# A change to a kernel

A Trainium2 kernel in raw Bass. Each change is traced through the code before it is run; then its result is given, and at the end why.

## The inputs

From the reference program:

~~~python
D_MODEL = 2048
BATCH = 1
SEQ = 1024
DEPTH = 1
DEC_BATCH = 1
DEC_SEQ = 64
PAST_LEN = 128
CHUNK = 64
D_SSM = D_MODEL // 2
D_ATT = D_MODEL // 2
D_INNER = D_SSM + D_ATT
SSM_GROUP = 16
N_GROUPS = D_SSM // SSM_GROUP
STATE_DIM = 64
HEAD_DIM = 128
N_HEADS = D_ATT // HEAD_DIM
Q_BLOCK = 128
D_PROJ = 2 * D_SSM + 4 * D_ATT + N_HEADS
EPS = 1e-6
F_BIAS_INIT = 3.0
DT_MIN = 0.001
DT_MAX = 0.1
kernel_name = "hymba_s5_fox_streaming_encoder"
~~~

The reference program's inputs, by name, type and shape:

~~~text
x_prompt: float32 [1, 1024, 2048]
x_sample: float32 [1, 64, 2048]
cache_k: float32 [1, 1, 128, 8, 128]
cache_v: float32 [1, 1, 128, 8, 128]
cache_logf: float32 [1, 1, 128, 8]
state_ssm_re: float32 [1, 1, 64, 64]
state_ssm_im: float32 [1, 1, 64, 64]
norm_gain: float32 [1, 2048]
w_in: float32 [1, 2048, 6152]
b_f: float32 [1, 8]
q_norm_gain: float32 [1, 128]
k_norm_gain: float32 [1, 128]
ssm_log_dt: float32 [1, 64]
ssm_a_re: float32 [1, 64, 64]
ssm_a_im: float32 [1, 64, 64]
ssm_b_re: float32 [1, 64, 64, 16]
ssm_b_im: float32 [1, 64, 64, 16]
ssm_c_re: float32 [1, 64, 16, 64]
ssm_c_im: float32 [1, 64, 16, 64]
ssm_d: float32 [1, 64, 16]
w_glu: float32 [1, 1024, 1024]
b_glu: float32 [1, 1024]
ssm_out_norm: float32 [1, 1024]
att_out_norm: float32 [1, 1024]
w_out: float32 [1, 2048, 2048]
~~~

## The kernel

This version passes the check below. Parts that the changes do not touch are left out, as marked.

~~~python
import math
from contextlib import ExitStack
import concourse.bass as bass
import concourse.mybir as mybir
D_MODEL, SEQ, DEC, PAST = 2048, 1024, 64, 128
D_SSM = D_ATT = 1024
NH, HD = 8, 128
NG, GC, NP = 64, 16, 64
D_PROJ = 2 * D_SSM + 4 * D_ATT + NH
EPS = 1e-6
P = 128
TOK = SEQ + DEC
KT = D_MODEL // P
TT = SEQ // P + 1
# ... lines 15 to 19 left out
RAW, SPL = 4, 4
PIECE = 2
# ... lines 22 to 24 left out
CT = SEQ + PAST + DEC
PKW = NPR * 4 + 4 * 4 * GC + 1
# ... lines 27 to 32 stand in the diff
                 norm_gain, w_in, b_f, q_norm_gain, k_norm_gain, ssm_log_dt, ssm_a_re, ssm_a_im,
                 ssm_b_re, ssm_b_im, ssm_c_re, ssm_c_im, ssm_d, w_glu, b_glu,
                 ssm_out_norm, att_out_norm, w_out,
                 y_prompt, y_sample, k_prompt, v_prompt, logf_prompt, hre_prompt, him_prompt,
                 k_sample, v_sample, logf_sample, hre_sample, him_sample):
    f32, r32, bf16, i32 = mybir.dt.float32, mybir.dt.float32r, mybir.dt.bfloat16, mybir.dt.int32
    ALU, ACT, AX = mybir.AluOpType, mybir.ActivationFunctionType, mybir.AxisListType
    ds = bass.ds
    V, S, G, T = nc.vector, nc.scalar, nc.gpsimd, nc.tensor
    ctx = ExitStack()
    sems, phase = {}, [0]
    def sem(name):
        if name not in sems:
            sems[name] = nc.alloc_semaphore(name=f"{name}_{phase[0]}")
        return sems[name]
    def stand(eng, name):
        eng.sem_inc(sem("stand_" + name), 1)
    def pool_of(stack):
        def sb(name, shape, dt=f32):
            return stack.enter_context(nc.sbuf_tensor(name, shape, dt))
# ... lines 53 to 60 left out
        def then(self, ins):
            self.eng.wait_ge(self.sem, self.step(ins))
# ... lines 63 to 82 left out
    w_out_v = w_out[0].rearrange("(k p) n -> p k n", p=P)
    with ctx:
        sb = pool_of(ctx)
        ident = sb("ident", [P, P])
        maskb = sb("maskb", [P, P], bf16)
        ones = sb("ones", [P, 1])
        delta = sb("delta", [P, GC])
        vec = sb("vec", [P, 34])
# ... lines 91 to 96 stand in the diff
        TB = ctx.enter_context(nc.psum_tensor("TB", [P, 5 * 512], f32))
        def group(bank, b, p=slice(0, P)):
            return bank[p, 512 * b:512 * b + COLS[b][1]]
        def cols(a, b):
            return a[:, COLS[b][0]:COLS[b][0] + COLS[b][1]]
        def halves(bank, a, p=slice(0, P)):
            return ((bank[p, 0:1024].rearrange("p (b c) -> p b c", b=2)[:, :, 0:CW],
                     a[:, 0:2 * CW].rearrange("p (b c) -> p b c", b=2)), (group(bank, 2, p), cols(a, 2)))
        class Weights:
# ... lines 106 to 113 left out
            def load(self, eng, m, s, col, k, view=None, apart=False):
                eng.wait_ge(self.lo, self.base + m + 1)
                if apart:
                    stand(eng, "load")
                eng.dma_start(wraw[:, s % RAW], (self.view if view is None else view)[:, k:k + PIECE, ds(col, P)]).then_inc(self.w_in[s % RAW], 16)
            def split_hi(self, m, s, loads):
                S.wait_ge(self.w_in[s % RAW], 16 * (self.turns + loads))
                S.wait_ge(self.mm, self.base + m + 1)
                S.copy(whi[:, s % SPL], wraw[:, s % RAW]).then_inc(self.hi, 1)
            def split_lo(self, m, s):
                V.wait_ge(self.hi, self.base + m + 1)
                V.tensor_tensor(wlo[:, s % SPL], wraw[:, s % RAW], whi[:, s % SPL].bitcast(f32),
                                ALU.subtract).then_inc(self.lo, 1)
# ... lines 127 to 142 left out
            def multiplied(self, m):
                return self.base + m + 1 + SPL
# ... lines 145 to 152 left out
        XH, XL = sb("XH", [P, KT, TOK], r32), sb("XL", [P, KT, TOK], r32)
# ... lines 154 to 215 left out
        def state_space(st):
# ... lines 217 to 245 left out
            HP = KT // PIECE
# ... lines 247 to 296 left out
                def load(j, s):
                    col = j * P + (P if s < HP else D_SSM)
                    W.load(sp, number(j, s), s, col, PIECE * (s % HP))
# ... lines 300 to 963 left out
                            def free(b):
                                pe.wait_ge(e["ga"], 5 * j + 1 + b)
                                if b == 1:
                                    pe.wait_ge(e["gd"], j + 1)
                        elif s == HP:
                            def free(b):
                                if b == 1:
                                    pe.wait_ge(e["gd"], j + 2)
                                else:
                                    pe.wait_ge(e["ga"], 5 * j + 4 + b // 2)
# ... lines 974 to 1014 left out
        def attention(st, W, past):
# ... lines 1016 to 1030 stand in the diff
            CK, CV, KPT = sbp("CK", [PAST, P]), sbp("CV", [PAST, P]), sbp("KPT", [P, PAST])
            qg, bf = sbp("qg", [P, 1]), sbp("bf", [NH, 1])
            mx, md, nmx, rsum, rrec = (sbp(n, [P, 1]) for n in ("mx", "md", "nmx", "rsum", "rrec"))
            DM = sbp("DM", [P, P])
            NPC = 4 * KT // PIECE
            NR = 9
# ... lines 1037 to 1054 left out
            KG = D_SSM // P
            GP = KG // PIECE
            ZH, ZL = XH[:, 0:KG], XL[:, 0:KG]
            YH, YL = XH, XL
# ... lines 1059 to 1082 stand in the diff
            S_AT = (0, 3, 5, 7, 10, 13, 16, 21, 24)
# ... lines 1084 to 1086 left out
            SQ_AT = {8: (0, QR), 19: (1, KR)}
# ... lines 1088 to 1091 left out
            QN_AT, KN_AT, YSQ_AT, KT_AT, VT_AT = 18, 27, 29, 29, 31
# ... lines 1093 to 1101 stand in the diff
                return ROWS[at.index(s)], at.index(s)
            def state_space_over(eng):
                eng.wait_ge(past["zg_out"], 16 * 8)
                eng.wait_ge(past["zs_out"], 16 * 8)
                eng.wait_ge(past["fin_out"], 64 * 8)
                eng.wait_ge(gate_out, 48)
            def sync(sp, state_space):
# ... lines 1109 to 1122 left out
                def load_ya(k):
                    sp.wait_ge(W.mm, W.multiplied(GLU0 - NPC // 4 + (KG + k) // PIECE))
                    sp.wait_ge(e["y_out"], 16 * (k + 1))
                    sp.dma_start(raw(XL[:, KG + k]), ya_s[k * P:(k + 1) * P, :]).then_inc(yain[k], 16)
                def load_ys(k):
# ... lines 1128 to 1135 stand in the diff
                        load_z(k)
                def load_gate(n):
                    if n == 0:
                        sp.wait_ge(e["v_mm"], NH)
                        sp.wait_ge(e["k_out"], 32 * NH)
                    else:
                        sp.wait_ge(e["yg"], stands["yg"] + n)
                    sp.dma_start(ZG[:], zg_s[n * P:(n + 1) * P, :]).then_inc(e["zs_in"], 16)
                    sp.dma_start(ZS, zs_s[n * P:(n + 1) * P, :]).then_inc(e["zs_in"], 16)
                AHEAD = RAW + SPL
                for s in range(RAW, KG * GP):
                    glu_piece(s)
                    if s - RAW < KG - 1:
# ... lines 1149 to 1173 stand in the diff
                pool.dma_start(fl[:], fg_s[NH:2 * NH, :]).then_inc(e["g_in"], 16)
# ... lines 1175 to 1219 left out
                def finish_glu(n):
                    pool.wait_ge(e["yg"], stands["yg"] + n + 1)
                    pool.dma_start(ys_s[n * P:(n + 1) * P, :], SG[:]).then_inc(e["ys_out"], 16)
                for n in range(KG):
                    if n:
# ... lines 1225 to 1262 stand in the diff
                    o.then(S.activation(tabs[:], epsc[:], func))
                def square_glu(n):
                    act.wait_ge(e["yg"], stands["yg"] + n + 1)
                    if n:
                        act.wait_ge(e["sqs"], stands["sqs"] + n)
                    if n == KG - 1:
                        act.wait_ge(e["sqa"], NH)
                    S.activation(QG[:], SG[:], ACT.Square).then_inc(e["sqg"], 1)
# ... lines 1271 to 1280 left out
                def split_ys(k):
                    if k < KG - 1:
                        act.wait_ge(ysin[k], 48)
                        S.activation(YH[:, k], raw(XL[:, k]), ACT.Copy, scale=vec[:, 16 + k:17 + k]).then_inc(f["yshi"], 1)
                    else:
# ... lines 1286 to 1291 stand in the diff
                        if last and s in Z_AT:
                            for k in Z_AT[s]:
                                split_z(k)
                        if not gemm and s % GP == GP - 1:
# ... lines 1296 to 1325 left out
                        if gemm:
                            m = s + SPL
                            W.split_hi(h * NPC + m, m, h * (NPC // RAW) + m // RAW + 1)
                            if not att:
                                tail(s)
                                if s == 6:
                                    state_space_over(act)
                                    S.copy(onesr[:], ones[:].to_broadcast([P, P])).then_inc(e["or"], 1)
                            if not att and s == 8:
                                act.wait_ge(e["g_d"], 2)
                                S.activation(fe[:], fl[:], ACT.Exp).then_inc(e["g_a"], 1)
# ... lines 1337 to 1343 stand in the diff
                            w = RT_AT[s]
                            table(ACT.Sqrt)
                            act.wait_ge(e["ss_mm"], 2 * h + w + 1)
                            S.activation(SQ[:, 0:SEQ], TB[:, 0:SEQ], ACT.Sqrt, bias=epsc[:], scale=1.0 / HD)
                            S.activation(SQ[:, SEQ:TOK], TB[:, 3 * 512:3 * 512 + DEC], ACT.Sqrt, bias=epsc[:],
                                         scale=1.0 / HD).then_inc(e["rt"], 1)
# ... lines 1350 to 1384 left out
                        if gemm and s == KT_AT:
                            act.wait_ge(e["k_mm"], h + 1)
                            act.wait_ge(e["k_out"], 32 * h)
                            S.copy(KO[:, 0:4], TB[:, 0:512].rearrange("p (m d) -> p m d", m=4))
                            S.copy(KO[0:DEC, TT - 1], TB[0:DEC, 4 * 512:4 * 512 + P]).then_inc(e["k_act"], 1)
                        if not gemm and s in YA_AT:
# ... lines 1391 to 1396 stand in the diff
                            act.wait_ge(e["v_mm"], h + 1)
                            act.wait_ge(e["v_out"], 32 * h)
                            S.copy(VT[:, 0:4], TB[:, 1024:1536].rearrange("p (m d) -> p m d", m=4))
                            S.copy(VT[0:DEC, TT - 1], TB[0:DEC, 4 * 512:4 * 512 + P]).then_inc(e["v_act"], 1)
# ... lines 1401 to 1407 left out
                part(None, False, True, NH - 1)
# ... lines 1409 to 1437 stand in the diff
                    dve.wait_ge(e["sig"], stands["sig"] + 3 * n + 3)
# ... lines 1439 to 1441 left out
                    V.scalar_tensor_tensor(SG[:], SG[:], 0.5, ZS, ALU.mult, ALU.mult).then_inc(e["yg"], 1)
                def gates(s):
# ... lines 1444 to 1454 left out
                    if s == 12:
# ... lines 1456 to 1461 left out
                        V.tensor_tensor_scan(cum0, one8, fx[:, 0:SEQ], 0.0, ALU.mult, ALU.add).then_inc(e["g_cum"], 1)
                    if s == 13:
                        dve.wait_ge(e["g_cum"], 3)
                        V.tensor_tensor_scan(cum1, one8[:, 0:PAST + DEC], lfs, 0.0, ALU.mult, ALU.add).then_inc(e["g_cum"], 1)
# ... lines 1466 to 1471 stand in the diff
                        dve.wait_ge(e["sqs"], stands["sqs"] + n)
                        V.tensor_tensor(SQS[:], SQS[:], QG[:], ALU.add).then_inc(e["sqs"], 1)
                    else:
                        dve.wait_ge(e["sqa"], NH - 1)
                        V.tensor_copy(SQS[:], QG[:]).then_inc(e["sqs"], 1)
                def rest_z(k):
                    dve.wait_ge(e["zhi"], stands["zhi"] + k + 1)
                    V.tensor_tensor(ZL[:, k], raw(XL[:, k]), ZH[:, k].bitcast(f32), ALU.subtract).then_inc(e["zlo"], 1)
                def rest_ya(k):
                    dve.wait_ge(f["yahi"], stands["yahi"] + k + 1)
# ... lines 1482 to 1488 stand in the diff
                    last = isinstance(h, int) and h == NH - 1
                    for s in range(NPC):
                        if last and s in Z_AT:
# ... lines 1492 to 1501 left out
                        if gemm:
                            m = s + SPL
                            W.split_lo(h * NPC + m, m)
                            if not att:
                                tail(s)
                                if s == 6:
                                    state_space_over(dve)
                                    V.tensor_scalar(qg[:], vec[:, 32:33], HD ** -0.5, None, ALU.mult).then_inc(e["qg"], 1)
                                    V.tensor_scalar(vec[:, 8:16], vec[:, 8:16], 0.5, None, ALU.mult).then_inc(e["qg"], 1)
# ... lines 1511 to 1517 stand in the diff
                        if att and s in O_AT:
                            i, p = row_at(s, O_AT)
                            n = keys(i)[1]
                            dve.wait_ge(e["o_mm"], NR * ha + p + 1)
# ... lines 1522 to 1561 left out
                        for w in range(2):
                            for x, at in enumerate(REC_AT[w]):
                                if gemm and at == s:
                                    if x == 0:
                                        dve.wait_ge(e["rt"], 2 * h + w + 1)
                                    a = SQ[:, RW * x:RW * (x + 1)]
# ... lines 1568 to 1573 stand in the diff
                            V.scalar_tensor_tensor(KN[:], KR[:], vec[:, 33:34], SQ[:], ALU.mult, ALU.mult).then_inc(e["kn"], 1)
                        if gemm and s == KT_AT:
# ... lines 1576 to 1589 left out
                def scales(w):
                    dve.wait_ge(f["ss"], stands["ss"] + 2 - w)
                    sums = TB[:, 4 * 512 + TT * w:4 * 512 + TT * (w + 1)]
                    ms, rt, rr, tmp = (rm[:, i, w] for i in range(4))
                    V.tensor_scalar(ms, sums, 1.0 / D_SSM, EPS, ALU.mult, ALU.add).then_inc(f["ms"], 1)
                    dve.wait_ge(f["rt"], stands["rt"] + 2 - w)
                    o.then(V.reciprocal(rr, rt))
# ... lines 1597 to 1679 stand in the diff
                        if gemm:
                            def free(b):
# ... lines 1682 to 1692 left out
                        else:
                            def free(b):
                                if s == 0:
                                    pe.wait_ge(e["ga"], 9 * NH - 2 + b)
                                else:
                                    pe.wait_ge(e["sig"], stands["sig"] + s // GP * 3 - 2 + b)
# ... lines 1699 to 1810 left out
                def sums(w):
                    if w:
                        pe.wait_ge(e["sqa"], NH)
                        pe.wait_ge(e["y"], NR * NH)
# ... lines 1815 to 1895 stand in the diff
        with ExitStack() as st:
            second = attention(st, ring, past)
            with nc.Block() as block:
                @block.sync
                def _(sp):
# ... lines 1901 to 1905 left out
                def _(act):
# ... lines 1907 to 1911 left out
                def _(dve):
# ... lines 1913 to 1951 left out
~~~

## The check

Each version is built for the chip and then run in the instruction-level simulator with its race detector on. The run must end, and the outputs must be finite and agree with the reference within bounds. A version can fail by a data race, a semaphore race, a deadlock, NaN or inf, wrong values, a read of memory that it has not written, or a refusal by the build. The simulator fills memory that was never written with NaN and refuses most reads of bytes that still belong to an earlier tile.

## Change 1, to the kernel above

~~~diff
--- before.py
+++ after.py
@@ -27,6 +27,8 @@
 CW = 384
 COLS = ((0, CW), (CW, CW), (2 * CW, TOK - 2 * CW))
 YB = 6
+NW = 512
+ORING = 6
 MAGIC = 12582912.0
 NEG = -1e30
 def build_kernel(nc, x_prompt, x_sample, cache_k, cache_v, cache_logf, state_ssm_re, state_ssm_im,
@@ -91,6 +93,9 @@
         epsc = sb("epsc", [P, 1])
         tabs = sb("tabs", [P, 1])
         wraw = sb("wraw", [P, RAW, PIECE, P])
+        with ExitStack() as over:
+            over.enter_context(nc.sbuf_tensor("wlo_under", [P, SPL, PIECE, P], f32))
+            wlof = over.enter_context(nc.sbuf_tensor("wlof", [P, SPL, PIECE, P], f32))
         whi = sb("whi", [P, SPL, PIECE, P], r32)
         wlo = sb("wlo", [P, SPL, PIECE, P], r32)
         GB = ctx.enter_context(nc.psum_tensor("GB", [P, 3 * 512], f32))
@@ -1016,15 +1021,28 @@
             sbp = pool_of(st)
             with ExitStack() as over:
                 SQL = over.enter_context(nc.sbuf_tensor("SQL", [P, TOK], r32))
+            with ExitStack() as over:
+                YSS = over.enter_context(nc.sbuf_tensor("YSS", [P, KT // 2, P], r32))
             SQ, SQA = sbp("SQ", [P, TOK]), sbp("SQA", [P, TOK])
+            with ExitStack() as over:
+                XO = over.enter_context(nc.sbuf_tensor("XO", [P, TT - 1, NW], f32))
             QR, KR = (sbp(n, [P, TOK]) for n in ("QR", "KR"))
             with ExitStack() as over:
                 SQH = over.enter_context(nc.sbuf_tensor("SQH", [P, TOK], r32))
-            VR, ZR = (sbp(n, [P, TOK]) for n in ("VR", "ZR"))
+            VR = sbp("VR", [P, TOK])
+            KO = sbp("KO", [P, TT, P])
+            with ExitStack() as over:
+                YSA = over.enter_context(nc.sbuf_tensor("YSA", [P, KT // 2, P], r32))
+            ZR = sbp("ZR", [P, TOK])
             onesr = sbp("onesr", [P, P], r32)
+            with ExitStack() as over:
+                over.enter_context(nc.sbuf_tensor("OLO_under", [P, ORING, NW], f32))
+                OLF = over.enter_context(nc.sbuf_tensor("OLF", [P, ORING, NW], f32))
+            with ExitStack() as over:
+                OHI = over.enter_context(nc.sbuf_tensor("OHI", [P, ORING, NW], r32))
+                OLO = over.enter_context(nc.sbuf_tensor("OLO", [P, ORING, NW], r32))
             QN, KN = sbp("QN", [P, TOK]), sbp("KN", [P, TOK])
             VT = sbp("VT", [P, TT, P])
-            KO = sbp("KO", [P, TT, P])
             NCB = sbp("NCB", [P, CT])
             PR = sbp("PR", [P, SEQ])
             PT = sbp("PT", [P, SEQ])
@@ -1059,24 +1077,41 @@
             SG, QG, ZG, ZS = QR, KR, VR, KO[:].rearrange("p m d -> p (m d)")[:, 0:TOK]
             SQS = SQ
             RB = (SQS, SQA)
-            rm = NCB[:, 0:8 * TT].rearrange("p (i w m) -> p i w m", i=4, w=2)
-            OT = (VR, KR)
-            TM = ZR
-            XO = (VT, KO)
-            NCH = D_MODEL // P
-            HPC = KG // PIECE
-            NPO = 2 * HPC
+            rm = CK[:, 0:8 * TT].rearrange("p (i w m) -> p i w m", i=4, w=2)
+            NQ = 2 * D_MODEL // NW
+            NA = TT
+            OUT0 = NH * NPC + KG * GP
             GLU0 = NH * NPC
-            OUT0 = GLU0 + KG * GP
             zin, ysin = ld_x[:KG], ld_x[:KG - 1]
             yain = [free_sem(f"yain{k}") for k in range(KG - 1)]
-            onames = ("yahi", "yalo", "yshi", "yslo", "ss", "ms", "rt", "rr", "rs", "bc_mm", "bc", "ea", "sa", "es", "ot", "t_mm", "add")
+            onames = ("yahi", "yalo", "yshi", "yslo", "ss", "ms", "rt", "rs", "hi", "lo", "freed", "acc", "tmp", "ev", "yst")
             f = {n: free_sem(n) for n in onames}
-            f.update((n, sem("out_" + n)) for n in ("x_in0", "x_in1", "o_out0", "o_out1", "end_mm", "end_out"))
-            def out_piece(n, s):
-                return OUT0 + n * NPO + s
-            def out_k(s):
-                return KG + PIECE * s if s < HPC else PIECE * (s - HPC)
+            f.update((n, sem("out_" + n)) for n in ("x_in0", "x_in1", "o_out0", "o_out1", "end_out"))
+            def out_slot(c):
+                i = c % KG
+                if i < ORING:
+                    return OHI[:, i], OLO[:, i], OLF[:, i]
+                half = slice(2 * (i - ORING), 2 * (i - ORING) + 2)
+                return tuple(a[:, half].rearrange("p a b c -> p (a b c)") for a in (whi, wlo, wlof))
+            def out_k(c):
+                return c % KG + (KG if c // KG % 2 == 0 else 0)
+            def out_loaded(eng, c):
+                eng.wait_ge(W.w_in[c % RAW], 16 * (W.turns + OUT0 // RAW + c // RAW + 1))
+            def out_bank(a, p=slice(0, P)):
+                b = a % 8
+                return GB[p, 512 * b:512 * (b + 1)] if b < 3 else TB[p, 512 * (b - 3):512 * (b - 2)]
+            def residual_of(t):
+                if t == 4:
+                    return wraw[0:DEC, 0:2].rearrange("p a b c -> p (a b c)")
+                return XO[:, t if t < 4 else t - 1]
+            def rows_of(a, t, j):
+                prompt, sample = a
+                n = slice(j * NW, (j + 1) * NW)
+                if t == 4:
+                    return sample[0][:, n]
+                m = t if t < 4 else t - 1
+                return prompt[0, m * P:(m + 1) * P, n]
+            TMP = wraw[0:DEC, 2:4].rearrange("p a b c -> p (a b c)")
             def raw(slot):
                 return slot.bitcast(f32)
             ROWS = (0, 1, 2, 8, 3, 4, 5, 6, 7)
@@ -1093,9 +1128,8 @@
             RW = TOK // REC
             Z_AT = {26: (0, 1), 27: (2, 3), 28: (4, 5), 30: (6, 7)}
             YA_AT = {1: 0, 9: 1, 14: 2, 17: 3, 20: 4, 22: 5, 25: 6, 29: 7}
-            YS_AT = {0: (0, 1), 2: (2, 3), 3: (4, 5), 4: (6, 7)}
-            SUM_AT, SCALE_AT, BC_AT = {0: 1, 4: 0}, {1: 1, 5: 0}, {5: 1, 7: 0}
-            TR_AT, BC_AT_ATT = 2, 5
+            OUT_AT = {30: (0, 1), 31: (2,)}
+            SUM_AT = {1: 1, 4: 0}
             def keys(i):
                 return (P * (i + 1), P) if i < NR - 1 else (PAST + DEC, DEC)
             def row_at(s, at):
@@ -1128,8 +1162,21 @@
                     sp.wait_ge(W.mm, W.multiplied(OUT0 - GP + k // PIECE))
                     sp.wait_ge(e["ys_out"], 16 * (k + 1))
                     sp.dma_start(raw(XL[:, k]), ys_s[k * P:(k + 1) * P, :]).then_inc(ysin[k], 16)
-                def out_load(n, s):
-                    W.load(sp, out_piece(n, s), s, n * P, out_k(s), w_out_v, apart=s == HPC)
+                def out_load(c):
+                    q, i = divmod(c, KG)
+                    if c >= RAW:
+                        sp.wait_ge(f["lo"], stands["lo"] + c - RAW + 1)
+                    if q == 0:
+                        if i < ORING:
+                            sp.wait_ge(e["o_mm"], NR * NH)
+                        else:
+                            sp.wait_ge(W.mm, W.multiplied(OUT0 - 1))
+                    elif i < KG - 1:
+                        sp.wait_ge(f["freed"], stands["freed"] + (KG - 1) * (q - 1) + i + 1)
+                    else:
+                        sp.wait_ge(f["acc"], stands["acc"] + NA * q)
+                    n = q // 2 * NW
+                    sp.dma_start(out_slot(c)[2], w_out_v[:, out_k(c), n:n + NW]).then_inc(W.w_in[c % RAW], 16)
                 for s in range(RAW):
                     glu_piece(s)
                     for k in range(PIECE * s, PIECE * (s + 1)):
@@ -1149,25 +1196,21 @@
                         load_ya(s - RAW)
                     if s >= AHEAD and (s - AHEAD) % GP == 0:
                         load_gate((s - AHEAD) // GP)
-                for s in range(NPO):
-                    out_load(0, s)
-                    if s % GP == 0 and s // GP < AHEAD // GP:
-                        load_gate(KG - AHEAD // GP + s // GP)
-                    if s >= HPC:
-                        for k in range(PIECE * (s - HPC), min(PIECE * (s - HPC + 1), KG - 1)):
-                            load_ys(k)
-                with sp.Fori(1, NCH) as n:
-                    for s in range(NPO):
-                        out_load(n, s)
-                stand(sp, "load")
-                c = (NCH - 1) * P
-                for i in range(2):
-                    sp.wait_ge(f["add"], stands["add"] + 2 * (NCH - 1) + i + 1)
-                    sp.dma_start(y_prompt[0].rearrange("(m p) n -> p m n", p=P)[:, 4 * i:4 * i + 4, c:c + P], XO[1][:, 4 * i:4 * i + 4]
-                                 ).then_inc(f["end_out"], 16)
-                sp.wait_ge(f["add"], stands["add"] + 2 * (NCH - 1) + 3)
-                sp.dma_start(y_sample[0][:, c:c + P], XO[1][0:DEC, TT - 1]).then_inc(f["end_out"], 16)
-                sp.wait_ge(f["end_out"], 48)
+                load_gate(KG - 2)
+                for c in range(2):
+                    out_load(c)
+                load_gate(KG - 1)
+                for c in range(2, KG):
+                    out_load(c)
+                for k in range(KG - 1):
+                    load_ys(k)
+                for c in range(KG, NQ * KG):
+                    out_load(c)
+                j = NQ // 2 - 1
+                for t in range(NA):
+                    sp.wait_ge(f["ev"], stands["ev"] + NA * (NQ - 1) + t + 1)
+                    sp.dma_start(rows_of((y_prompt, y_sample), t, j), residual_of(t)).then_inc(f["end_out"], 16)
+                sp.wait_ge(f["end_out"], 16 * NA)
             def gpsimd(pool):
                 state_space_over(pool)
                 pool.dma_start(fx[:], fg_s[0:NH, :]).then_inc(e["g_in"], 16)
@@ -1225,38 +1268,37 @@
                         finish_glu(n - 1)
                 part(None, False, True, NH - 1)
                 pool.wait_ge(e["v_out"], 32 * NH)
-                def residual(n, b, turn):
-                    if turn is not None:
-                        pool.wait_ge(f[f"o_out{b}"], 32 * turn)
-                        stand(pool, "pool")
-                    pool.dma_start(XO[b][:, 0:TT - 1], x_prompt[0].rearrange("(m p) n -> p m n", p=P)[:, :, ds(n * P, P)]
-                                   ).then_inc(f[f"x_in{b}"], 16)
-                    pool.dma_start(XO[b][0:DEC, TT - 1], x_sample[0][:, ds(n * P, P)]).then_inc(f[f"x_in{b}"], 16)
-                def join(n, b):
-                    if isinstance(n, int) and n == 0:
-                        pool.wait_ge(f["sa"], stands["sa"] + 1)
-                    pool.wait_ge(f["es"], stands["es"] + 2 * n + 2)
-                    stand(pool, "pool")
-                    G.tensor_tensor(OT[b][:], OT[b][:], TM[:], ALU.add).then_inc(f["ot"], 1)
-                def store(n, b):
-                    pool.wait_ge(f["add"], stands["add"] + 2 * n + 2)
-                    stand(pool, "pool")
-                    pool.dma_start(y_prompt[0].rearrange("(m p) n -> p m n", p=P)[:, :, ds(n * P, P)], XO[b][:, 0:TT - 1]
-                                   ).then_inc(f[f"o_out{b}"], 16)
-                    pool.dma_start(y_sample[0][:, ds(n * P, P)], XO[b][0:DEC, TT - 1]).then_inc(f[f"o_out{b}"], 16)
-                residual(0, 0, None)
-                pool.wait_ge(e["yg"], stands["yg"] + KG)
+                SETS = (range(5), range(5, NA))
+                def residual(j, b):
+                    if j:
+                        pool.wait_ge(f[f"o_out{b}"], 16 * len(SETS[b]) * j)
+                    for t in SETS[b]:
+                        pool.dma_start(residual_of(t), rows_of((x_prompt, x_sample), t, j)).then_inc(f[f"x_in{b}"], 16)
+                def store(j, b):
+                    for t in SETS[b]:
+                        pool.wait_ge(f["ev"], stands["ev"] + NA * (2 * j + 1) + t + 1)
+                        pool.dma_start(rows_of((y_prompt, y_sample), t, j), residual_of(t)).then_inc(f[f"o_out{b}"], 16)
+                def sample_tile(dst, k):
+                    for src, c in ((YH, 0), (YL, DEC)):
+                        G.tensor_copy(dst[:, :, c:c + DEC], src[:, k:k + KG, SEQ:TOK]).then_inc(f["yst"], 1)
+                pool.wait_ge(e["ysq"], NH)
+                pool.wait_ge(f["yalo"], stands["yalo"] + KG)
+                sample_tile(YSA, KG)
+                pool.wait_ge(f["yslo"], stands["yslo"] + 1)
+                pool.wait_ge(e["sqs"], stands["sqs"] + KG)
                 pool.wait_ge(e["k_out"], 32 * NH)
-                residual(1, 1, None)
-                join(0, 0)
-                with pool.Fori(0, NCH // 2 - 1) as i:
+                pool.wait_ge(W.mm, W.multiplied(OUT0 - 1))
+                for b in range(2):
+                    residual(0, b)
+                pool.wait_ge(f["ss"], stands["ss"] + 2)
+                pool.wait_ge(f["yslo"], stands["yslo"] + KG)
+                sample_tile(YSS, 0)
+                for j in range(NQ // 2 - 1):
                     for b in range(2):
-                        store(2 * i + b, b)
-                        residual(2 * i + b + 2, b, i + 1)
-                        join(2 * i + b + 1, 1 - b)
-                store(NCH - 2, 0)
+                        store(j, b)
+                        residual(j + 1, b)
                 for b in range(2):
-                    pool.wait_ge(f[f"o_out{b}"], 32 * (NCH // 2 - b))
+                    pool.wait_ge(f[f"o_out{b}"], 16 * len(SETS[b]) * (NQ // 2 - 1))
             def scalar(act, tail):
                 o = Order(act, "act_tables")
                 def table(func):
@@ -1286,6 +1328,10 @@
                         act.wait_ge(e["yg"], stands["yg"] + KG)
                         act.wait_ge(W.mm, W.multiplied(OUT0 - 1))
                         S.activation(YH[:, k], SG[:], ACT.Copy, scale=vec[:, 16 + k:17 + k]).then_inc(f["yshi"], 1)
+                def out_hi(c):
+                    out_loaded(act, c)
+                    hi, _, src = out_slot(c)
+                    S.copy(hi, src).then_inc(f["hi"], 1)
                 def part(h, gemm, att, ha):
                     last = isinstance(h, int) and h == NH - 1
                     for s in range(NPC):
@@ -1337,7 +1383,7 @@
                             if not att and s == 9:
                                 act.wait_ge(e["g_d"], 3)
                                 S.activation(fe[:], fe[:], ACT.Ln).then_inc(e["g_a"], 1)
-                        else:
+                        elif s + SPL < KG * GP:
                             m = NH * NPC + s + SPL
                             W.split_hi(m, m, m // RAW + 1)
                         if gemm and s in RT_AT:
@@ -1391,6 +1437,9 @@
                             split_ya(YA_AT[s])
                         if not gemm and s % GP == 0 and s:
                             square_glu(s // GP - 1)
+                        if not gemm and s in OUT_AT:
+                            for c in OUT_AT[s]:
+                                out_hi(c)
                         if gemm and s == NPC - 2:
                             table(ACT.Silu)
                         if gemm and s == VT_AT:
@@ -1409,29 +1458,29 @@
                 def root(w):
                     act.wait_ge(f["ms"], stands["ms"] + 2 - w)
                     S.activation(rm[:, 1, w], rm[:, 0, w], ACT.Sqrt).then_inc(f["rt"], 1)
-                def spread(w):
-                    act.wait_ge(f["bc_mm"], stands["bc_mm"] + 2 - w)
-                    for b in range(3):
-                        S.copy(cols(RB[w], b), group(GB, b)).then_inc(f["bc"], 1)
-                def out_chunk(n):
-                    first = isinstance(n, int) and n == 0
-                    for s in range(NPO):
-                        m = out_piece(n, s + SPL)
-                        if not (isinstance(n, int) and n == NCH - 1 and s + SPL >= NPO):
-                            W.split_hi(m, s + SPL, (OUT0 + s + SPL) // RAW + n * (NPO // RAW) + 1)
-                        if first and s in YS_AT:
-                            for k in YS_AT[s]:
-                                split_ys(k)
-                        if first and s in SCALE_AT:
-                            root(SCALE_AT[s])
-                            if SCALE_AT[s]:
-                                square_glu(KG - 1)
-                        if first and s in BC_AT:
-                            spread(BC_AT[s])
-                out_chunk(0)
-                with act.Fori(1, NCH - 1) as n:
-                    out_chunk(n)
-                out_chunk(NCH - 1)
+                for c in (3, 4):
+                    out_hi(c)
+                square_glu(KG - 1)
+                split_ys(KG - 1)
+                out_hi(5)
+                root(1)
+                for c in (6, 7):
+                    out_hi(c)
+                root(0)
+                for k in range(KG - 1):
+                    split_ys(k)
+                def take_low(q):
+                    act.wait_ge(f["acc"], stands["acc"] + NA * q + 5)
+                    if q:
+                        act.wait_ge(f["ev"], stands["ev"] + NA * (q - 1) + 5)
+                    else:
+                        act.wait_ge(W.mm, W.multiplied(OUT0 - 1))
+                    S.copy(TMP, out_bank(NA * q + 4, slice(DEC, P))).then_inc(f["tmp"], 1)
+                for q in range(NQ):
+                    take_low(q)
+                    if q + 1 < NQ:
+                        for c in range(KG * (q + 1), KG * (q + 2)):
+                            out_hi(c)
             def vector(dve, tail):
                 o = Order(dve, "dve_att")
                 def gate_glu(n):
@@ -1466,6 +1515,10 @@
                         V.tensor_scalar(cum0, cum0, -1.0, None, ALU.mult).then_inc(e["g_neg"], 1)
                         dve.wait_ge(e["g_cum"], 4)
                         V.tensor_scalar(cum1, cum1, -1.0, None, ALU.mult).then_inc(e["g_neg"], 1)
+                def out_lo(c):
+                    dve.wait_ge(f["hi"], stands["hi"] + c + 1)
+                    hi, lo, src = out_slot(c)
+                    V.tensor_tensor(lo, src, hi.bitcast(f32), ALU.subtract).then_inc(f["lo"], 1)
                 def add_squares(n):
                     dve.wait_ge(e["sqg"], stands["sqg"] + n + 1)
                     if n:
@@ -1482,7 +1535,7 @@
                     V.scalar_tensor_tensor(YL[:, KG + k], raw(XL[:, KG + k]) if k < KG - 1 else ZR[:], vec[:, 24 + k:25 + k],
                                            YH[:, KG + k].bitcast(f32), ALU.mult, ALU.subtract).then_inc(f["yalo"], 1)
                 def rest_ys(k):
-                    dve.wait_ge(f["yshi"], stands["yshi"] + k + 1)
+                    dve.wait_ge(f["yshi"], stands["yshi"] + (k + 1) % KG + 1)
                     V.scalar_tensor_tensor(YL[:, k], raw(XL[:, k]) if k < KG - 1 else SG[:], vec[:, 16 + k:17 + k],
                                            YH[:, k].bitcast(f32), ALU.mult, ALU.subtract).then_inc(f["yslo"], 1)
                 def part(h, gemm, att, ha):
@@ -1511,7 +1564,7 @@
                                     dve.wait_ge(e["qg"], 2)
                             if not att:
                                 gates(s)
-                        else:
+                        elif s + SPL < KG * GP:
                             W.split_lo(NH * NPC + s + SPL, s + SPL)
                         if not gemm and s % GP == 1 and s > 1:
                             add_squares(s // GP - 1)
@@ -1568,6 +1621,9 @@
                                     o.then(V.reciprocal(a, a))
                         if not gemm and s in YA_AT:
                             rest_ya(YA_AT[s])
+                        if not gemm and s in OUT_AT:
+                            for c in OUT_AT[s]:
+                                out_lo(c)
                         if gemm and s == QN_AT:
                             V.scalar_tensor_tensor(QR[:], QR[:], qg[:], SQ[:], ALU.mult, ALU.mult).then_inc(e["qn_r"], 1)
                         if gemm and s == KN_AT:
@@ -1597,83 +1653,45 @@
                     o.then(V.tensor_tensor(tmp, rr, rr, ALU.mult))
                     o.then(V.scalar_tensor_tensor(tmp, tmp, -0.5, ms, ALU.mult, ALU.mult))
                     V.scalar_tensor_tensor(rr, tmp, 1.5, rr, ALU.add, ALU.mult).then_inc(f["rs"], 1)
-                def take_att(n, b):
-                    dve.wait_ge(W.mm, W.multiplied(out_piece(n, HPC - 1)))
-                    for (src, dst), (_, r) in zip(halves(GB, OT[b]), halves(GB, RB[1])):
-                        if isinstance(n, int) and n == 0:
-                            V.tensor_copy(dst, src).then_inc(f["ea"], 1)
-                        else:
-                            V.tensor_tensor(dst, src, r, ALU.mult).then_inc(f["ea"], 1)
-                def scale_att(b):
-                    dve.wait_ge(f["bc"], stands["bc"] + 3)
-                    dve.wait_ge(f["ea"], stands["ea"] + 2)
-                    V.tensor_tensor(OT[b][:], OT[b][:], RB[1][:], ALU.mult).then_inc(f["sa"], 1)
-                def take_ssm(n, b):
-                    dve.wait_ge(W.mm, W.multiplied(out_piece(n, NPO - 1)))
-                    if isinstance(n, int) and n == 0:
-                        dve.wait_ge(f["bc"], stands["bc"] + 6)
+                def take(q, t):
+                    a, j, w = NA * q + t, q // 2, 1 - q % 2
+                    n = DEC if t == 4 else P
+                    m = (t, TT - 1, t - 1)[(t > 3) + (t > 4)]
+                    x, scale = residual_of(t), rm[0:n, 2, w, m:m + 1]
+                    dve.wait_ge(f["acc"], stands["acc"] + a + 1)
+                    dve.wait_ge(f["rs"], stands["rs"] + 2)
+                    if w:
+                        b = t > 4
+                        dve.wait_ge(f[f"x_in{int(b)}"], 16 * (4 if b else 5) * (j + 1))
                     else:
-                        dve.wait_ge(f["ot"], stands["ot"] + n)
-                        stand(dve, "dve")
-                    for (src, dst), (_, r) in zip(halves(TB, TM), halves(TB, RB[0])):
-                        V.tensor_tensor(dst, src, r, ALU.mult).then_inc(f["es"], 1)
-                def add_residual(n, b, turn):
-                    dve.wait_ge(f["t_mm"], stands["t_mm"] + n + 1)
-                    dve.wait_ge(f[f"x_in{b}"], 32 * turn)
-                    stand(dve, "dve")
-                    V.tensor_tensor(XO[b][0:DEC, TT - 1], XO[b][0:DEC, TT - 1], TB[0:DEC, 2 * 512:2 * 512 + P],
-                                    ALU.add).then_inc(f["add"], 1)
-                    V.tensor_tensor(XO[b][:, 0:TT - 1], XO[b][:, 0:TT - 1],
-                                    TB[:, 3 * 512:5 * 512].rearrange("p (m n) -> p m n", n=P), ALU.add).then_inc(f["add"], 1)
-                def end_ssm(n, b):
-                    for g in range(3):
-                        if g < 2:
-                            dve.wait_ge(f["end_mm"], g + 1)
-                        else:
-                            dve.wait_ge(W.mm, W.multiplied(out_piece(n, NPO - 1)))
-                        if g == 0:
-                            dve.wait_ge(f["ot"], stands["ot"] + n)
-                        V.tensor_tensor(cols(TM, g), group(TB, g), cols(RB[0], g), ALU.mult).then_inc(f["es"], 1)
-                        dve.wait_ge(f["es"], stands["es"] + 2 * n + g + 1)
-                        V.tensor_tensor(cols(OT[b], g), cols(OT[b], g), cols(TM, g), ALU.add).then_inc(f["ot"], 1)
-                def end_residual(n, b, turn):
-                    dve.wait_ge(f[f"x_in{b}"], 32 * turn)
-                    for i in range(2):
-                        dve.wait_ge(f["t_mm"], stands["t_mm"] + n + i + 2)
-                        V.tensor_tensor(XO[b][:, 4 * i:4 * i + 4], XO[b][:, 4 * i:4 * i + 4],
-                                        TB[:, (3 + i) * 512:(4 + i) * 512].rearrange("p (m n) -> p m n", n=P), ALU.add).then_inc(f["add"], 1)
-                    V.tensor_tensor(XO[b][0:DEC, TT - 1], XO[b][0:DEC, TT - 1], TB[0:DEC, 2 * 512:2 * 512 + P],
-                                    ALU.add).then_inc(f["add"], 1)
+                        dve.wait_ge(f["ev"], stands["ev"] + a - NA + 1)
+                    if t == 4:
+                        dve.wait_ge(f["tmp"], stands["tmp"] + q + 1)
+                        o.then(V.scalar_tensor_tensor(x, TMP, scale, x, ALU.mult, ALU.add))
+                    V.scalar_tensor_tensor(x, out_bank(a, slice(0, n)), scale, x, ALU.mult, ALU.add).then_inc(f["ev"], 1)
                 gate_glu(KG - 1)
-                def out_chunk(n, b, turn):
-                    first = isinstance(n, int) and n == 0
-                    for s in range(NPO):
-                        if s == HPC - 1:
-                            take_att(n, b)
-                        if s == NPO - 1:
-                            if isinstance(n, int) and n == NCH - 1:
-                                end_ssm(n, b)
-                            else:
-                                take_ssm(n, b)
-                        if not (isinstance(n, int) and n == NCH - 1 and s + SPL >= NPO):
-                            W.split_lo(out_piece(n, s + SPL), s + SPL)
-                        if first and s in YS_AT:
-                            for k in YS_AT[s]:
-                                rest_ys(k)
-                        if first and s in SCALE_AT:
-                            scales(SCALE_AT[s])
-                            if SCALE_AT[s]:
-                                add_squares(KG - 1)
-                        if first and s == BC_AT_ATT + 1:
-                            scale_att(b)
-                        if not first and s == TR_AT:
-                            add_residual(n - 1, 1 - b, turn)
-                out_chunk(0, 0, 0)
-                with dve.Fori(0, NCH // 2 - 1) as i:
-                    out_chunk(2 * i + 1, 1, i + 1)
-                    out_chunk(2 * i + 2, 0, i + 1)
-                out_chunk(NCH - 1, 1, NCH // 2)
-                end_residual(NCH - 1, 1, NCH // 2)
+                for c in (3, 4):
+                    out_lo(c)
+                add_squares(KG - 1)
+                rest_ys(KG - 1)
+                out_lo(5)
+                scales(1)
+                for c in (6, 7):
+                    out_lo(c)
+                scales(0)
+                for k in range(KG - 1):
+                    rest_ys(k)
+                for q in range(NQ):
+                    for t in range(5):
+                        take(q, t)
+                    if q + 1 < NQ:
+                        for c in range(KG * (q + 1), KG * (q + 1) + 6):
+                            out_lo(c)
+                    for t in range(5, NA):
+                        take(q, t)
+                    if q + 1 < NQ:
+                        for c in range(KG * (q + 1) + 6, KG * (q + 2)):
+                            out_lo(c)
             def tensor(pe, tail):
                 def part(h, gemm, att, ha):
                     for s in range(NPC):
@@ -1815,81 +1833,55 @@
                     else:
                         pe.wait_ge(e["sqs"], stands["sqs"] + KG)
                     for m in range(TT):
-                        c = min(m * P, TOK - P)
-                        ins = T.matmul(TB[:, 4 * 512 + TT * w + m:4 * 512 + TT * w + m + 1], RB[w][:, c:c + P],
-                                       ones[:], start=True, stop=True)
-                    ins.then_inc(f["ss"], 1)
-                def broadcast(w):
-                    pe.wait_ge(f["rs"], stands["rs"] + 2 - w)
-                    pe.wait_ge(f["ea"], stands["ea"] + 2)
-                    if w == 0:
-                        pe.wait_ge(f["bc"], stands["bc"] + 3)
-                    for m in range(TT):
-                        p = slice(0, P) if m < TT - 1 else slice(P - DEC, P)
-                        n = min(P, TOK - m * P)
-                        c = 512 * (m // 3) + m % 3 * P
-                        ins = T.matmul(GB[:, c:c + n], rm[p, 2, w, m:m + 1].to_broadcast([n, P]), ident[p, p],
-                                       start=True, stop=True)
-                    ins.then_inc(f["bc_mm"], 1)
-                def transposes(n, b):
-                    pe.wait_ge(f["ot"], stands["ot"] + n + 1)
-                    if not isinstance(n, int) or n:
-                        pe.wait_ge(f["add"], stands["add"] + 2 * n)
-                    pe.wait_ge(f["es"], stands["es"] + 2 * n + 2)
-                    stand(pe, "pe")
-                    T.transpose(TB[0:DEC, 2 * 512:2 * 512 + P], OT[b][:, SEQ:TOK], ident[:])
-                    for m in range(TT - 1):
-                        ins = T.transpose(TB[:, 3 * 512 + m * P:3 * 512 + (m + 1) * P], OT[b][:, m * P:(m + 1) * P], ident[:])
-                    ins.then_inc(f["t_mm"], 1)
-                def end_transposes(n, b):
-                    pe.wait_ge(f["add"], stands["add"] + 2 * n)
-                    for g in range(3):
-                        pe.wait_ge(f["ot"], stands["ot"] + n + g + 1)
-                        for m in range(3 * g, 3 * g + 3):
-                            if m < TT - 1:
-                                ins = T.transpose(TB[:, 3 * 512 + m * P:3 * 512 + (m + 1) * P], OT[b][:, m * P:(m + 1) * P], ident[:])
-                            else:
-                                ins = T.transpose(TB[0:DEC, 2 * 512:2 * 512 + P], OT[b][:, SEQ:TOK], ident[:])
-                        ins.then_inc(f["t_mm"], 1)
-                def out_chunk(n, b):
-                    first = isinstance(n, int) and n == 0
-                    for s in range(NPO):
-                        free = None
-                        if s == 0:
-                            def free(i):
-                                if first:
-                                    pe.wait_ge(e["sig"], stands["sig"] + 3 * KG - 2 + i)
-                                else:
-                                    pe.wait_ge(f["ea"], stands["ea"] + 2 * n - (i < 2))
-                                    pe.wait_ge(f["bc"], stands["bc"] + 6)
-                        elif s == HPC:
-                            def free(i):
-                                if first:
-                                    pe.wait_ge(e["y"], NR * NH)
-                                else:
-                                    pe.wait_ge(f["es"], stands["es"] + 2 * n - (i < 2))
-                                    if i == 2:
-                                        pe.wait_ge(f["add"], stands["add"] + 2 * n - 1)
-                        if first:
-                            if s < HPC:
-                                pe.wait_ge(f["yalo"], stands["yalo"] + PIECE * (s + 1))
-                            else:
-                                pe.wait_ge(f["yslo"], stands["yslo"] + PIECE * (s - HPC + 1))
-                        W.multiply(out_piece(n, s), s, out_k(s), s % HPC == 0, s % HPC == HPC - 1, free=free,
-                                   bank=GB if s < HPC else TB,
-                                   signal=f["end_mm"] if isinstance(n, int) and n == NCH - 1 and s == NPO - 1 else None)
-                        if first and s in SUM_AT:
-                            sums(SUM_AT[s])
-                        if first and s in BC_AT:
-                            broadcast(BC_AT[s])
-                        if not first and s == TR_AT:
-                            transposes(n - 1, 1 - b)
-                out_chunk(0, 0)
-                with pe.Fori(0, NCH // 2 - 1) as i:
-                    out_chunk(2 * i + 1, 1)
-                    out_chunk(2 * i + 2, 0)
-                out_chunk(NCH - 1, 1)
-                end_transposes(NCH - 1, 1)
+                        c, d = min(m * P, TOK - P), 4 * 512 + TT * w + m
+                        T.matmul(TB[:, d:d + 1], RB[w][:, c:c + P], ones[:], start=True, stop=True)
+                    T.matmul(TB[0:DEC, d:d + 1], RB[w][:, SEQ:TOK], ones[:], start=True, stop=True).then_inc(f["ss"], 1)
+                def accumulator_free(a):
+                    if a >= 8:
+                        pe.wait_ge(f["ev"], stands["ev"] + a - 7)
+                    elif a < 3:
+                        pe.wait_ge(e["sig"], stands["sig"] + 3 * KG - 2 + a)
+                    else:
+                        pe.wait_ge(e["y"], NR * NH)
+                        if a == 7:
+                            pe.wait_ge(f["ms"], stands["ms"] + 2)
+                def block(q, i, t):
+                    c, a = KG * q + i, NA * q + t
+                    k = out_k(c)
+                    hi, lo, _ = out_slot(c)
+                    first, last = i == 0, i == KG - 1
+                    if first:
+                        accumulator_free(a)
+                    bank = out_bank(a)
+                    if t == 4:
+                        T.matmul(bank, (YSA if q % 2 == 0 else YSS)[:, i], hi, start=first, stop=False)
+                        ins = T.matmul(out_bank(a, slice(0, DEC)), YH[:, k, SEQ:TOK], lo, start=False, stop=last)
+                    else:
+                        m = t if t < 4 else t - 1
+                        x = slice(m * P, (m + 1) * P)
+                        T.matmul(bank, YH[:, k, x], hi, start=first, stop=False)
+                        T.matmul(bank, YL[:, k, x], hi, start=False, stop=False)
+                        ins = T.matmul(bank, YH[:, k, x], lo, start=False, stop=last)
+                    if last:
+                        ins.then_inc(f["acc"], 1)
+                    elif t == NA - 1:
+                        ins.then_inc(f["freed"], 1)
+                for q in range(NQ):
+                    for i in range(KG):
+                        pe.wait_ge(f["lo"], stands["lo"] + KG * q + i + 1)
+                        if q == 0:
+                            pe.wait_ge(f["yalo"], stands["yalo"] + i + 1)
+                        if q == 1 and i == 0:
+                            pe.wait_ge(f["yslo"], stands["yslo"] + KG)
+                        for t in range(5):
+                            if t == 4 and i == 0 and q < 2:
+                                pe.wait_ge(f["yst"], stands["yst"] + 2 * q + 2)
+                            block(q, i, t)
+                        if q == 0 and i in SUM_AT:
+                            sums(SUM_AT[i])
+                    for i in range(KG):
+                        for t in range(5, NA):
+                            block(q, i, t)
             return sync, scalar, vector, gpsimd, tensor
         with ExitStack() as st:
             ring, past, first = state_space(st)
~~~

### Trace

1. The diff in order.
- Top: constants `NW`, `ORING`; f32 alias `wlof` at `wlo`'s address.
- Attention allocations: `KO` moved before `ZR`; aliases `YSS` (on `SQ`), `XO` (from `QR`), `YSA` (on `ZR`), `OLF`/`OLO` and `OHI` (from `QN`).
- `rm` moves from `NCB` to `CK`. New helpers `out_slot`, `out_bank`, `residual_of`. Semaphores `hi`, `lo`, `freed`, `acc`, `tmp`, `ev`, `yst` replace the old set.
- Sync: `out_load(c)` for 64 chunks, `load_gate` order, final stores.
- Pool: `residual`, `store`, `sample_tile`.
- ACT: `out_hi`, `take_low`, new tail order.
- DVE: `out_lo`, `take`, new tail order around `scales`.
- PE: `sums` with an extra matmul, `block`, `accumulator_free`; the broadcast and the transposes go.

2. Aliases in bytes. `wlo_under` sits on `whi`, so `wlof` sits on `wlo`; the load lands in the low slot, `hi` is rounded from it and `lo` overwrites it in place, after `hi`. `XO` is 8*512*4 = 16384; `QR`+`KR`+`VR` = 13056, so it ends 3328 bytes into `KO` (4608). `YSA` and `YSS` take 4096 of 4352. From `QN`: `QN`, `KN` end at 8704, `VT` at 13312, `NCB` at 18176, `PR` at 22272, `PT` at 26368. `OHI` is 0 to 12288 and `OLO`/`OLF` 12288 to 24576. `rm` in `CK` needs 72 of 128 columns and lies past this. The extents fit.

3. Load counts. NPC = 32, GP = 4, OUT0 = 256+32 = 288, and 288/4 = 72 turns per `w_in`. `out_loaded` for c = 0 wants 72+1 turns and for c = 63 wants 72+15+1. The guards `s + SPL < KG * GP` drop the old prefetch splits, so counts agree. Slot reuse: c = 8 waits `freed` 1, c = 14 waits 7, c = 15 waits `acc` 9; c = 63 waits `acc` 63, the end of q = 6. These close.

4. Could the main loop deadlock? q = 0: a = 8 reuses bank 0 and waits `ev` 1, from `take(0,0)`. q = 1, t = 4: a = 13 waits `ev` 6, which is `take(0,5)`; DVE reaches it after `out_lo(8..13)`, whose loads need `freed` 1 to 6 from q = 0's second PE loop, already finished. At q = 7, a = 71 waits `ev` 64, take a = 63 (q = 7, t = 0), which is taken after `acc` 64 from the first loop. No cycle. In the start-up, `out_hi(2)` at s = 31 needs `load_gate(7)`, hence `yg` 7, already required by `square_glu(6)` at s = 28.

5. Are the values right? `YSA[:, i]` holds YH's 64 sample columns, then YL's; rows 64 to 127 of the bank get YL*hi, rows 0 to 63 get YH*hi and then YH*lo. `take_low` copies rows 64:128 to `TMP`, and `take` adds both parts with the same scale. Row choice: t = 4 gives m = 8, t = 5 gives 4, t = 8 gives 7. The extra matmul in `sums` rewrites rows 0:64 of column m = 8 with the sample sums. `rest_ys` waits (k+1)%8+1: k = 7 wants 1, k = 0 wants 2, matching ACT's order. Each DVE instruction has at most one PSUM tensor input. The arithmetic holds.

6. The pool overlays. `XO` is filled after `yslo` 1 (`SG` read), `sqs` KG (`QG` read), `k_out`, and `v_out`. `YSA` waits `ysq` and `yalo` KG, after `ZR`'s last printed readers. `YSS` waits `ss` 2, so PE has finished with `SQ`. Residual counts: 5 and 4 DMAs, waits 80(j+1) and 64(j+1). These are ordered.

7. Who still reads `VT` when `OLF` slot 0 is loaded? Bytes 12288 to 13312 are `VT[:, 7:9]`. The guard in `out_load` is `sp.wait_ge(e["o_mm"], NR * NH)`, which covers PE. The store of head 7 from `VT` is covered by `v_out` 32*8; the printed waits are ACT's `v_out, 32 * h` (at most 224) and pool's `pool.wait_ge(e["v_out"], 32 * NH)`, and no printed sync wait follows the pool's one before `out_load(0)`. Sync's `load_gate(0)` asks for `k_out` 32*NH but not for `v_out`. The old code put the residual into `VT` only behind that pool wait. The lines that issue the v store and part of sync are left out, so this stays an unproved, but possible, race.

8. Bank 7 during `sums`. Both calls write `TB[:, 4*512 + TT*w + m]`: w = 1 uses columns 9 to 17, w = 0 columns 0 to 8, all of TB's fifth bank. DVE's `scales(1)` reads columns 9 to 17 of that bank after `ss` 1, through `V.tensor_scalar(ms, sums, ...)`. PE issues `sums(0)` at i = 4. Does anything hold `sums(0)` back until that read is over?

9. PE's waits from `sums(1)` (i = 1) to `sums(0)`: `lo` 3, 4, 5, `yalo` 3, 4, 5, and in `sums(0)` itself `pe.wait_ge(e["sqs"], stands["sqs"] + KG)`. `accumulator_free` runs only at i = 0. The `ms` wait is for a = 7, reached in the second loop, after `sums(0)`. So the latest DVE events PE requires are `out_lo(4)` and `add_squares(KG - 1)`.

10. DVE's new tail order: `out_lo(3)`, `out_lo(4)`, `add_squares(KG - 1)`, `rest_ys(KG - 1)`, `out_lo(5)`, `scales(1)`. Both events precede `scales(1)`. In the old order the line `scales(SCALE_AT[s])` came before `add_squares(KG - 1)`, so `sqs` KG implied that the read had passed; the reordering loses that implication. DVE still has `rest_ys` and `out_lo(5)`, the latter waiting for a load and ACT's `hi` 6, before its read.

11. What that means. PE may write bank 7 on partitions 0 to 127 while DVE reads the same bank and quadrants. The Trainium skill's PSUM page says that TensorE write and VectorE read on one bank × quadrant raise `PSUM_COLLISION` even at disjoint columns, and that guarding is by bank × quadrant, not by address. The columns are disjoint, so a detector working by bytes alone would not see it.

12. Weighing. Deadlock, space and arithmetic close. The unordered accesses of bank 7 are fully shown by printed lines; the `VT` overwrite before `v_out` is a second unordered pair, dependent on hidden lines. Both are the same kind of fault. A data race, with the PSUM bank conflict the better proved, is the expected first failure; a pass would need byte-level checking and a hidden order on `v_out`.

Verdict before the run: it fails with a data race (chance of passing: 27 in 100).

### Result

The version failed with a data race.

~~~text
PsumBankConflict: PSUM bank conflict (core 0): PE WRITE(TB) and the earlier DVE READ(TB) both use PSUM bank 7, partitions 0-31, and nothing orders them: the earlier instruction is DVE instruction #1745 and engine PE is only synchronized with DVE instructions through #1742.
Prior Instruction I-4394 : DVE TensorScalarPtr wait:S[sq_done_0]>=10 out=[dt.float32@CK_set+9:[[128, 128], [1, 9]]] in=[dt.float32@TB_set+2057:[[2560, 128], [1, 9]], 0.0009765625, 0.000001] op0=AluOpType.mult reverse0=False op1=AluOpType.add reverse1=False apply_transpose=False is_tensor_scalar_addr=False is_scalar_tensor_tensor=False is_tensor_tensor_scan=False negate_second_output=False  update:S[dt_bc_0]++1
Current Instruction I-9227 :  PE Matmult wait:S[pk_done_0]>=9 out=[dt.float32@TB_set+2048:[[2560, 128], [1, 1]]] in=[dt.float32@ones_set:[[1, 128], [1, 1]], dt.float32@SQ_set:[[1088, 128], [1, 128]]] start_tensor_calc=True stop_tensor_calc=True tile_size=(128, 128) tile_position=(0, 0) 
~~~

## Why change 1 failed

Another version passed the same check. Against the failing version:

~~~diff
--- before.py
+++ after.py
@@ -1831,6 +1831,7 @@
                         pe.wait_ge(e["sqa"], NH)
                         pe.wait_ge(e["y"], NR * NH)
                     else:
+                        pe.wait_ge(f["ms"], stands["ms"] + 1)
                         pe.wait_ge(e["sqs"], stands["sqs"] + KG)
                     for m in range(TT):
                         c, d = min(m * P, TOK - P), 4 * 512 + TT * w + m
@@ -1854,8 +1855,13 @@
                         accumulator_free(a)
                     bank = out_bank(a)
                     if t == 4:
-                        T.matmul(bank, (YSA if q % 2 == 0 else YSS)[:, i], hi, start=first, stop=False)
-                        ins = T.matmul(out_bank(a, slice(0, DEC)), YH[:, k, SEQ:TOK], lo, start=False, stop=last)
+                        ys, low = (YSA if q % 2 == 0 else YSS)[:, i], out_bank(a, slice(0, DEC))
+                        if first:
+                            T.matmul(bank, ys, hi, start=True, stop=False)
+                            T.matmul(low, YH[:, k, SEQ:TOK], lo, start=False, stop=False)
+                        else:
+                            T.matmul(low, YH[:, k, SEQ:TOK], lo, start=False, stop=False)
+                            ins = T.matmul(bank, ys, hi, start=False, stop=last)
                     else:
                         m = t if t < 4 else t - 1
                         x = slice(m * P, (m + 1) * P)
~~~

`sums` puts both sets of sums in the fifth bank of `TB`: `TB[:, d:d + 1]` with `d = 4 * 512 + TT * w + m`. For w = 1 that is columns 2057 to 2065, and for w = 0 it starts at 2048. With `GB` holding banks 0 to 2, this is bank 7. DVE's `V.tensor_scalar(ms, sums, ...)` in `scales(1)` reads from 2057 (I-4394), and PE's `sums(0)` writes 2048 (I-9227).

Before `sums(0)`, PE waits for `lo` 5 and for `sqs` at KG. The change places `scales(1)` after `add_squares(KG - 1)`, `rest_ys(KG - 1)` and `out_lo(5)`. Three DVE instructions on from `add_squares` comes the read, which matches #1742 against #1745. In the passing kernel `scales(SCALE_AT[s])` preceded `add_squares(KG - 1)`, so the `sqs` wait covered the read.

The added `pe.wait_ge(f["ms"], stands["ms"] + 1)` is met only when that read's instruction completes. It removes the reported conflict. The second hunk reorders the two sample matmuls of t = 4 outside its `if first` branch, so that there the one over all 128 rows comes last and carries `stop=last`. The message does not concern those lines, and the run does not show whether that hunk was needed to pass.

The deciding rule is in the message and on the Trainium skill's PSUM page: access is guarded by bank and quadrant, although the columns are disjoint. That page also says an overlap raises `PSUM_COLLISION` and returns wrong data, so a chip is exposed whenever the two meet in time (not run).

The trace in hindsight. Steps 8 to 10 decided it: `sums(0)` at i = 4 is held only by `lo` 5, `yalo` 5 and `sqs` KG, all reached before `scales(1)`. The message names that pair, and its gap of three DVE instructions is the order listed in step 10.

Step 7's `VT` doubt rested on left-out sync lines. Its lines stand unchanged in the version that passed, so the simulator's detector objected to no such pair there; what orders the v store before `out_load(0)` remains unprinted, and the pass settles nothing about the chip.

To carry over. When a change reorders one engine's queue, recheck each wait elsewhere that covered an earlier instruction only by implication, and count PSUM accesses by bank and quadrant, not by column.
